# A change to a kernel

A Trainium2 kernel in raw Bass. Each change is traced through the code before it is run; then its result is given, and at the end why.

## The inputs

From the reference program:

~~~python
D_MODEL = 1024
BATCH = 1
SEQ = 256
DEPTH = 2
HEAD_DIM = 64
RET_DIM = D_MODEL // 4
RET_HEADS = RET_DIM // HEAD_DIM
RET_CHUNK = 128
SSD_DIM = D_MODEL // 2
SSD_HEADS = SSD_DIM // HEAD_DIM
SSD_GROUPS = 2
SSD_STATE = 64
SSD_CONV = 4
SSD_CHUNK = 128
SSD_CONV_DIM = SSD_DIM + 2 * SSD_GROUPS * SSD_STATE
SWA_DIM = D_MODEL // 4
SWA_HEADS = SWA_DIM // HEAD_DIM
SWA_KV_HEADS = 2
SWA_KV_DIM = SWA_KV_HEADS * HEAD_DIM
WINDOW = 128
REL_BUCKETS = 32
REL_MAX_DIST = WINDOW
MIX_DIM = RET_DIM + SSD_DIM + SWA_DIM
IN_SIZES = (RET_DIM, RET_DIM, RET_DIM, RET_DIM,
            SSD_DIM, SSD_CONV_DIM, SSD_HEADS,
            SWA_DIM, SWA_KV_DIM, SWA_KV_DIM)
IN_DIM = sum(IN_SIZES)
D_FF = 2816
N_EXPERTS = 8
TOP_K = 2
D_FF_EXPERT = 3584
N_DENSE = (DEPTH + 1) // 2
N_MOE = DEPTH // 2
DEEPNORM_ALPHA = (2 * DEPTH) ** 0.25
DEEPNORM_BETA = (8 * DEPTH) ** -0.25
LN_EPS = 1e-5
CHUNK = 64
N_MEM = 256
MLSTM_HEADS = 4
MLSTM_WIDTH = D_MODEL
QKV_BLOCK = 4
MLSTM_CONV = 4
def setup_inputs(seed=0):
    out = dict(first_inputs(seed))
    for name, value in second_inputs(seed + 1).items():
        if name != "x":
            out[name + "_2"] = value
    return out
def setup_inputs(seed=0):
    import zlib
    import numpy as np
    out = dict(_drawn_inputs(seed))
    spreads = {}
    factors = {'conv_b': 3.517,
     'ssd_norm_w': 2.783,
     'sinks': 7.304,
     'router_b': 4.965,
     'ml_conv_b_2': 3.308,
     'ml_norm_g_2': 6.043,
     'ml_skip_2': 8.0,
     'cv_ln_g_2': 4.883,
     'cv_ln_b_2': 5.718,
     'cv_b_pw_2': 3.518,
     'norm_x_2': 8.0,
     'norm_mem_2': 8.0,
     'norm_ffn_2': 2.706,
     'ffn_b_up_2': 2.691,
     'ffn_dw_b_2': 2.776,
     'final_norm_2': 2.786}
    for name, (base, spread) in spreads.items():
        noise = np.random.default_rng([zlib.crc32(name.encode()), seed]).standard_normal(out[name].shape)
        drawn = base * np.exp(spread * noise) if base else spread * noise
        out[name] = __import__('jax').numpy.asarray(drawn.astype(out[name].dtype))
    for name, factor in factors.items():
        out[name] = (out[name] * factor).astype(out[name].dtype)
    return out
~~~

## The kernel

This version passes the check below. Parts that the changes do not touch are left out, as marked.

~~~python
import math
import numpy as np
import concourse.bass as bass
from concourse import mybir
from contextlib import ExitStack
F32 = mybir.dt.float32
F32R = mybir.dt.float32r
I32 = mybir.dt.int32
ACT = mybir.ActivationFunctionType
ALU = mybir.AluOpType
AX = mybir.AxisListType.X
AP = bass.AP
D = 1024
# ... lines 14 to 26 left out
C_DEC, C_BD, C_LOW, C_IOT, C_HOT = 800, 1824, 1856, 1920, 2048
# ... lines 28 to 56 left out
def param_rows(A):
    two = lambda nm: (nm + "0", nm + "1")
    rows = [(("c",), 8, A["c"].rearrange("a (r q) -> (a r) q", q=128))]
# ... lines 60 to 65 left out
    for nm, r, key in (("norm_mix", 8, "norm_mix_2"), ("b_in", 48, "b_in_2"), ("ml_conv_b", 8, "ml_conv_b_2"),
# ... lines 67 to 70 left out
        rows.append((two(nm), r, A[key].rearrange("l (r q) -> (l r) q", q=128)))
    for nm, r, key in (("ml_conv_w", 32, "ml_conv_w_2"), ("cv_dw_w", 248, "cv_dw_w_2"), ("ffn_dw_w", 132, "ffn_dw_w_2")):
        rows.append((two(nm), r, A[key].rearrange("l k (r q) -> (l k r) q", q=128)))
    return rows
# ... lines 75 to 151 left out
    def up(self, *step):
        self.n += self.unit
        self.total = max(self.total, self.n)
        if step:
            assert self.at.setdefault(step, self.n) == self.n, step
        return self.sem, self.unit
# ... lines 158 to 169 left out
def view(ap, *dims):
    return AP(ap.tensor, ap.offset, [list(ap.ap[0])] + [list(d) for d in dims])
# ... lines 172 to 174 left out
def emit_program(nc, ctx, A, out):
    signals = []
    def sig(name, unit=1):
        signals.append(Signal(ctx.enter_context(nc.semaphore(name)), unit))
        return signals[-1]
# ... lines 180 to 186 left out
    X = sb("X", [128, 2, D])
    CST = sb("CST", [128, C_HOT])
    PC = sb("PC", [128, 12 * 128])
    AR = sb("AR", [128, ARENA])
    MOD = sb("MOD", [128, 2, 48])
# ... lines 192 to 229 left out
    relb = sm(4)
    SMT = sm(256)
    HSC, HSH = sm(8), sm(8)
    FLAG = sm(1).bitcast(I32)
    cst0, cst, hot, xin, small = sig("cst0", 16), sig("cst", 16), sig("hot", 16), sig("xin", 16), sig("small", 16)
    par0, par, par_late = sig("par0", 16), sig("par", 16), sig("par_late", 16)
# ... lines 236 to 241 stand in the diff
    raw = [sig(f"raw{i}", 16) for i in range(NRAW + 6)]
    ada_in = [sig(f"ada{i}", 16) for i in range(6)]
    hi, lo, used = sig("hi"), sig("lo"), sig("used")
    pe_fm, act_fm, dve_fm, act_ev, pe_tm = sig("pe_fm"), sig("act_fm"), sig("dve_fm"), sig("act_ev"), sig("pe_tm")
    pe_front, act_front, dve_front = sig("pe_front"), sig("act_front"), sig("dve_front")
    pe_ada, dve_ada = sig("pe_ada"), sig("dve_ada")
    pe_mix, act_mix, dve_mix, pool_mix = sig("pe_mix"), sig("act_mix"), sig("dve_mix"), sig("pool_mix")
    pe_res, act_res, dve_res = sig("pe_res"), sig("act_res"), sig("dve_res")
    act_ffn, dve_ffn = sig("act_ffn"), sig("dve_ffn")
    pe_moe, act_moe, dve_moe = sig("pe_moe"), sig("act_moe"), sig("dve_moe")
    pe_two, act_two, dve_two, pool_two = sig("pe_two"), sig("act_two"), sig("dve_two"), sig("pool_two")
    pool_rs = sig("pool_rs")
    pe_rest, act_rest, dve_rest = sig("pe_rest"), sig("act_rest"), sig("dve_rest")
    rest_in = [sig("rest_in0", 16), sig("rest_in1", 16)]
    rows = param_rows(A)
# ... lines 257 to 262 left out
    for names, r, src in rows:
# ... lines 264 to 287 left out
    def modc(l, part, c):
        return MOD[:, l, 8 * part + c:8 * part + c + 1]
    mem_cols, early_cols = nc.dram_tensor("scr_mem", [128, 2048], F32), nc.dram_tensor("scr_keys", [5, 128, 512], F32)
# ... lines 291 to 299 left out
    ring, slot_of, before, held = [0, 1], [], [], {}
# ... lines 301 to 331 left out
    def load(s, i):
        if before[i] is not None:
            s.wait_ge(*(used if before[i] in whole else lo)(last_use.get(before[i], before[i])))
        elif slot_of[i] in (2, 3):
            s.wait_ge(*dve_ada("step", ADA1 - 1))
            s.wait_ge(*pe_ada("sum", 2))
        elif slot_of[i] == NRAW + 4:
            s.wait_ge(*dve_ada("step", 7))
        if i == CH["mf"][0]:
            s.wait_ge(*mem_out.all())
        if slot_of[i] == NRAW and before[i] is None:
            s.wait_ge(*dve_res("z", 1, 0, 1))
# ... lines 344 to 354 left out
    def split_lo_half(v, part):
# ... lines 356 to 363 left out
        else:
            z.then_inc(*dve_fm.up("half", i))
# ... lines 366 to 391 left out
    def mm_down(t, i, LH, LL, banks, first, last, finished=None):
# ... lines 393 to 424 left out
    def pe_gemm_fm(t, key, H, L, banks, ready):
        for j, i in enumerate(CH[key]):
# ... lines 427 to 430 left out
            if j == 0:
                for q in range(4):
                    t.wait_ge(*ready(q))
# ... lines 434 to 439 left out
    def pe_gemm_tm(t, key, H, L, banks, ready, between=None):
        for j, i in enumerate(CH[key]):
# ... lines 442 to 446 left out
            t.wait_ge(*ready(j))
            if between and j == 2:
                t.wait_ge(*lo(CH[key][3]))
                t.wait_ge(*ready(3))
# ... lines 451 to 455 left out
    def pe_gemm_blk(t, key, j, H, L, banks, ready):
        i = CH[key][j]
        t.wait_ge(*lo(i))
        t.wait_ge(*ready(2 * j + 1))
# ... lines 460 to 471 left out
    def pe_to_fm(t, tag, src, banks, half=None, order=(0, 1, 2, 3), ready=None):
        for n, cp in enumerate(order):
            b = banks[cp % len(banks)]
            if n >= len(banks):
                t.wait_ge(*dve_fm(tag, "lo", order[n - len(banks)]))
            if half and cp % 2 == 0:
                t.wait_ge(*half(cp // 2))
            if ready:
                t.wait_ge(*ready(cp))
# ... lines 481 to 505 left out
    def act_fm_scaled(a, tag, banks, H, scale, order=(0, 1, 2, 3)):
# ... lines 507 to 512 left out
    def dve_fm_scaled(v, tag, banks, H, L, scale, order=(0, 1, 2, 3)):
        for cp in order:
# ... lines 515 to 522 left out
            z.then_inc(*dve_fm.up(tag, "lo", cp))
    def act_fm_biased(a, tag, banks, func, scale, bias, cols=XF):
# ... lines 525 to 530 left out
    def dve_fm_biased(v, tag, H, L, cols=XF, amid=None):
        for cp in range(4):
# ... lines 533 to 536 left out
            v.tensor_copy(H[:, cs, :], cols[:, cs, :]).then_inc(*dve_fm.up())
            v.wait_ge(*dve_fm.last())
            v.tensor_tensor(L[:, cs, :], cols[:, cs, :], H[:, cs, :].bitcast(F32), ALU.subtract).then_inc(
                *dve_fm.up(tag, "lo", cp))
    def act_to_fm(a, tag, H, cols):
        for cp in range(4):
            a.wait_ge(*dve_fm(tag, "xf", cp))
            a.activation(H[:, 2 * cp:2 * cp + 2, :], cols[:, 2 * cp:2 * cp + 2, :], ACT.Copy).then_inc(*act_fm.up(tag, cp))
    def dve_lo_fm(v, tag, H, L, cp, cols):
        v.wait_ge(*act_fm(tag, cp))
        v.tensor_tensor(L[:, 2 * cp:2 * cp + 2, :], cols[:, 2 * cp:2 * cp + 2, :],
                        H[:, 2 * cp:2 * cp + 2, :].bitcast(F32), ALU.subtract).then_inc(*dve_fm.up(tag, "lo", cp))
    def pool_rsqrt(g, dst, src, eps, *step):
        g.tensor_scalar(dst, src, eps, None, ALU.add).then_inc(*pool_rs.up())
        g.wait_ge(*pool_rs.last())
        g.tensor_tensor(dst, dst, view(MHALF, [0, dst.shape[1]]), ALU.pow).then_inc(*pool_rs.up(*step))
    def act_softplus(a, sa, sv, tmps, *step, between=None):
# ... lines 554 to 557 left out
        a.activation(tt, tt, ACT.Exp, scale=-1.0).then_inc(*sa.up(*step, "exp"))
# ... lines 559 to 562 left out
    def dve_softplus(v, sa, sv, dst, src, sign, tmps, *step, between=(None, None)):
# ... lines 564 to 587 left out
        v.scalar_tensor_tensor(dst, x, 0.0, w, ALU.max, ALU.add).then_inc(*sv.up(*step))
# ... lines 589 to 595 left out
        last, stage_m = {}, [[], [], []]
# ... lines 597 to 617 left out
    def ada_load(s, m):
        n, parts, sl, slot, prev, _ = ADA[m]
        l, q, _ = ADA_SUM[n]
        k, c0, cols = parts[0]
        if prev is not None:
            s.wait_ge(*dve_ada("step", prev))
        elif m == ADA1:
            s.wait_ge(*dve_res("z", 0, 0, 1))
        o, r = 128 * q + c0, 128 * len(parts)
        s.dma_start(slot.rearrange("p (c n) -> p c n", n=cols) if len(parts) > 1 else slot,
                    A["w_ada"][l][128 * k:128 * k + r, o:o + cols].rearrange("(c p) n -> p c n", p=128) if len(parts) > 1
                    else A["w_ada"][l][128 * k:128 * k + r, o:o + cols]).then_inc(*ada_in[sl].up(m))
    def ada_step(v, m):
        n, parts, sl, slot, _, before_ = ADA[m]
        v.wait_ge(*ada_in[sl](m))
        for i, (k, c0, cols) in enumerate(parts):
# ... lines 634 to 639 left out
            else:
                v.wait_ge(*(dve_ada.last() if i else dve_ada("step", before_)))
                z = v.scalar_tensor_tensor(o, src, pcol("c", k), o, ALU.mult, ALU.add)
            z.then_inc(*(dve_ada.up("step", m) if i + 1 == len(parts) else dve_ada.up()))
    def pe_ada_sum(t, n, bank, at=0):
        t.wait_ge(*dve_ada("step", ADA_OF[n]))
# ... lines 646 to 648 left out
    def dve_ada_sum(v, n, bank, at=0):
        l, q0, r = ADA_SUM[n]
        v.wait_ge(*pe_ada("sum", n))
        z = v.tensor_tensor(MOD[:, l, q0:q0 + r], PS[:, bank, at:at + r], pcols(f"b_ada{l}", r, q0), ALU.add)
        for q in (8, 16, 32, 40):
            if q0 <= q < q0 + r:
                z.then_inc(*dve_ada.up())
                v.wait_ge(*dve_ada.last())
                z = v.tensor_scalar(MOD[:, l, q:q + 8], MOD[:, l, q:q + 8], 1.0, None, ALU.add)
        z.then_inc(*dve_ada.up("mod", n))
# ... lines 659 to 669 left out
    def pe_front_program(t):
# ... lines 671 to 688 left out
        for m, n in ((5, 6), (6, 5)):
            t.wait_ge(*dve_ada("step", m))
# ... lines 691 to 698 left out
    scr = nc.dram_tensor("scr_bias", [4, 128, 384], F32)
    def act_front_program(a):
        for n, (tile, dst, src) in enumerate(row_dmas):
            if tile == 0:
                a.dma_start(dst, src).then_inc(*(par0 if n else c_in).up())
        a.dma_start(POSI, A["positions"]).then_inc(*small.up())
        o = 0
        for src, n in ((A["dt_bias"], 16), (A["a_log"], 16), (A["d_skip"], 16), (A["sinks"], 8), (A["router_b"], 8),
                       (A["ml_b_gate_2"], 16)):
            a.dma_start(SROW[:, o:o + n], AP(src.tensor, src.offset, [[n, 1], [1, n]])).then_inc(*small.up())
            o += n
        for tile, dst, src in row_dmas:
            if tile:
                a.dma_start(dst, src).then_inc(*par.up())
# ... lines 713 to 729 left out
    def act_rotary(a):
        a.wait_ge(*pool_mix("angle"))
        a.activation(SIN, ang, ACT.Sin).then_inc(*act_front.up("sin"))
        a.activation(COS, ang, ACT.Sin, scale=0.5).then_inc(*act_front.up("cos"))
# ... lines 734 to 736 left out
    def act_bias_in(a):
        a.wait_ge(*bias_out.all())
        scr0 = scr[0, 0:1, 0:1]
        for h in range(4):
            a.dma_start(BT[:, h, :], AP(scr0.tensor, h * 128 * 384 + 127, [[383, 128], [1, 256]])).then_inc(*bias_in.up())
# ... lines 742 to 780 left out
    def act_late_params(a, n):
        if n == 0:
            a.wait_ge(*dve_fm(("f", 0), "lo", 3))
            a.dma_start(WR[:, :, :], A["router_w"][0].rearrange("(c p) n -> p c n", p=128)).then_inc(*misc.up())
        for dst, src in late_dmas[n::7]:
            a.dma_start(dst, src).then_inc(*par_late.up())
# ... lines 787 to 799 left out
    def pe_rows(t, tag, cols, bank=0):
        for h in range(2):
            turn(t, [(PS[:, bank + h, 128 * c:128 * c + 128], view(cols[:, 4 * h + c:4 * h + c + 1], [0, 128]))
                     for c in range(4)]).then_inc(*pe_res.up("rows", tag, h))
    def act_rows(a, tag, dst, bank=0):
        for h in range(2):
            a.wait_ge(*pe_res("rows", tag, h))
            a.activation(dst[:, 512 * h:512 * h + 512], PS[:, bank + h, :], ACT.Copy).then_inc(*act_res.up("rows", tag, h))
    LNR = ar(2048, 2, 1024)
    GB = ar(4096, 1024)
    TT = ar(0, 2, 1024)
    LG1, LB1 = ar(8960, 1024), ar(13056, 1024)
    def sp_gains(s, l, j):
        for q, nm in enumerate(("ln_g", "ln_b")):
            if (l, j, q) == (1, 0, 1):
# ... lines 815 to 822 stand in the diff
            for nb in range(2):
# ... lines 824 to 830 stand in the diff
                if q == 3:
                    normal(0)
                v.wait_ge(*bank_done(key, q))
                v.tensor_tensor(TT[:, k, ns], PS[:, 4 + q, :], GB[:, ns], ALU.mult).then_inc(*dve_res.up("tt", l, j, q))
                v.wait_ge(*dve_res.last())
                v.scalar_tensor_tensor(X[:, k, ns], X[:, k, ns], ALPHA, TT[:, k, ns], ALU.mult, ALU.add).then_inc(
                    *dve_res.up())
                v.wait_ge(*dve_res.last())
                v.bn_stats(STT[:, k, 6 * nb:6 * nb + 6], X[:, k, ns]).then_inc(*dve_res.up())
                if q == 0 and behind_first:
                    behind_first()
            v.wait_ge(*dve_res.last())
            v.bn_aggr(MV[:, k, :], STT[:, k, 0:12]).then_inc(*dve_res.up("var", l, j, k))
        between()
        normal(1)
    def dve_gains(v, l, j, k):
        v.wait_ge(*dve_res("z", l, j, 1))
        v.wait_ge(*gains(l, j, 1))
        v.tensor_tensor(X[:, k, :], X[:, k, :], LNR[:, 0, :], ALU.mult).then_inc(*dve_res.up())
        v.wait_ge(*dve_res.last())
        v.tensor_tensor(X[:, k, :], X[:, k, :], LNR[:, 1, :], ALU.add).then_inc(*dve_res.up("x", l, j, k))
    def dve_combine(v, l, j):
        nl, sc, sh = ((0, 32, 24), (1, 8, 0), (1, 32, 24))[2 * l + j]
        v.tensor_tensor(HSC, pcols(f"ln_g{l}{j}", 8), MOD[:, nl, sc:sc + 8], ALU.mult)
        v.tensor_tensor(HSH, pcols(f"ln_b{l}{j}", 8), MOD[:, nl, sc:sc + 8], ALU.mult).then_inc(*dve_res.up())
        v.wait_ge(*dve_res.last())
        v.tensor_tensor(HSH, HSH, MOD[:, nl, sh:sh + 8], ALU.add).then_inc(*dve_res.up("combined", l, j))
# ... lines 858 to 878 left out
    def pe_mixer1(t, l):
# ... lines 880 to 884 left out
        else:
            pe_rows_to_fm(t, ("h", 1), X, lambda tt, nb: dve_res("z" if tt else "z0", 0, 1, nb),
                          lambda cp: act_fm("mem", MEM_BANKS.index(cp)))
        ready = lambda q: dve_fm(("h", l), "lo", q)
        rows = lambda j, k: pe_gemm_blk(t, f"in{l}r{j}", k, X1H, X1L, [0, 1], ready)
        def turn_x(c):
            if c > 1:
                t.wait_ge(*act_mix("xs", l, c - 2))
            turn(t, [(PS[:, 4 + c % 2, 128 * tt:128 * tt + 128], XC1[:, c, 128 * tt:128 * tt + 128])
                     for tt in range(2)]).then_inc(*pe_mix.up("xs", l, c))
        def turn_qk(cp):
            t.wait_ge(*dve_mix("lg", l, 2 * cp))
            turn(t, [(PS[:, 6 + cp, 256 * ci + 128 * tt:256 * ci + 128 * tt + 128],
                      R[:, tt, 128 * (2 * cp + ci):128 * (2 * cp + ci) + 128])
                     for ci in range(2) for tt in range(2)]).then_inc(*pe_mix.up("qt", l, cp))
        def ret_scores(h):
# ... lines 901 to 903 left out
            t.matmul(PS[:, b, 256:384], QT1[pr, 2 + ch, 128:256], QT1[pr, ch, 128:256], start=True, stop=True).then_inc(
                *pe_mix.up("ret", l, h))
        def logits(h):
# ... lines 907 to 915 left out
            t.matmul(PS[:, b, 128:384], QK[pr, h // 2, 128:256], QK[pr, kc, :], start=True, stop=True).then_inc(
                *pe_mix.up("lg", l, h))
        def decay(h):
# ... lines 919 to 923 left out
            t.matmul(PS[:, b, 128:256], col(1), tri, start=False, stop=True).then_inc(*pe_mix.up("e8", l, h))
        def turn_probs(h):
# ... lines 926 to 928 left out
            if h == 1 and l == 0:
                t.wait_ge(*dve_ada("mod", 1))
            if h > 1:
                t.wait_ge(*act_mix("pt", l, h - 2))
            turn(t, [(PS[:, b, 128 * i:128 * i + 128], LG[:, h, 128 * i:128 * i + 128]) for i in range(3)]).then_inc(
                *pe_mix.up("pt", l, h))
        def cb(g):
# ... lines 936 to 938 left out
            t.matmul(PS[:, 4 + g, 256:384], XC1[pr, 4, 128:256], XC1[pr, 5, 128:256], start=True, stop=True).then_inc(
                *pe_mix.up("cb", l, g))
# ... lines 941 to 943 left out
        t.wait_ge(*dve_fm("half", chunks[0]))
        for q in range(4):
            t.wait_ge(*ready(q))
# ... lines 947 to 953 left out
        def turn_dt():
            t.wait_ge(*act_ev(f"in{l}dt", 0))
            turn(t, [(PS[:, 3, 8 * k:8 * k + 8], FDT[0:8, 128 * k:128 * k + 128]) for k in range(2)]).then_inc(
                *pe_mix.up("dt", l))
# ... lines 958 to 968 left out
        pe_gemm_fm(t, f"in{l}q", X1H, X1L, [6], ready)
# ... lines 970 to 973 left out
        t.matmul(PS[:, 3, 8:16], tri, AA[:, 8:16], start=False, stop=True).then_inc(*pe_mix.up("cs", l))
        pe_gemm_fm(t, f"in{l}k", X1H, X1L, [7], ready)
        pe_gemm_fm(t, f"in{l}v", X1H, X1L, [2], ready)
        t.wait_ge(*act_ev(f"in{l}k", 0))
        t.matmul(PS[:, 7, 0:256], swap, QK[:, 2, :], start=True, stop=True).then_inc(*pe_mix.up("ks", l))
# ... lines 979 to 982 left out
        rows(0, 0)
        t.wait_ge(*act_ev(f"in{l}v", 0))
        turn(t, [(PS[:, 2, 128 * k:128 * k + 128], FV[:, 128 * k:128 * k + 128]) for k in range(2)]).then_inc(
            *pe_mix.up("v", l))
# ... lines 987 to 990 left out
        rows(0, 1)
# ... lines 992 to 996 left out
        rows(1, 0)
# ... lines 998 to 1002 left out
        rows(1, 1)
# ... lines 1004 to 1008 left out
        rows(2, 0)
# ... lines 1010 to 1018 left out
        rows(2, 1)
# ... lines 1020 to 1029 left out
        z.then_inc(*pe_mix.up("inner", l))
# ... lines 1031 to 1036 left out
        z.then_inc(*pe_mix.up("pv", l))
        def turn_mix(cp):
            t.wait_ge(*dve_mix(("swa", "retout", "ssd", "ssd")[cp], l))
            turn(t, [(PS[:, MIX_BANKS[cp], 256 * ci + 128 * tt:256 * ci + 128 * tt + 128],
                      R[:, tt, 128 * (2 * cp + ci):128 * (2 * cp + ci) + 128])
                     for ci in range(2) for tt in range(2)]).then_inc(*pe_fm.up(("mix", l), cp))
        def y(k):
# ... lines 1044 to 1047 left out
                if k:
                    z = t.matmul(o, E8[:, h, 256:384], xv(1), start=False, stop=True)
            z.then_inc(*pe_mix.up("y", l, k))
        def out_rows(n):
            i = CH[f"out{l}"][n]
            t.wait_ge(*lo(i))
            t.wait_ge(*dve_fm(("mix", l), "lo", n))
# ... lines 1055 to 1062 stand in the diff
        turn_mix(0)
        y(1)
        turn_mix(1)
# ... lines 1066 to 1085 stand in the diff
            t.wait_ge(*dve_fm(("mix", l), "lo", 2 + n))
        mm_down_pair(t, pair, lambda n, c: X2H[:, 4 + 2 * n + c, :], lambda n, c: X2L[:, 4 + 2 * n + c, :], [4, 5, 6, 7],
                     f"out{l}").then_inc(*used.up(pair[1]))
    SQR = ar(10770, 2, 512)
    FIRST_BANKS = [4, 5, 0, 1]
    MIX_BANKS = (2, 3, 0, 1)
    LGB = (6, 3, 7, 2)
    def act_mixer1(a, l):
        def rows(j, dst, fn):
            a.wait_ge(*used(CH[f"in{l}r{j}"][1]))
            for k in range(2):
                a.activation(dst[:, k, :], PS[:, k, :], fn).then_inc(*act_ev.up(f"in{l}r{j}", k))
# ... lines 1098 to 1105 left out
        def ev_xs(c):
            a.wait_ge(*pe_mix("xs", l, c))
# ... lines 1108 to 1111 left out
        def probs(h):
            a.wait_ge(*pe_mix("pt", l, h))
# ... lines 1114 to 1118 left out
            a.wait_ge(*pool_mix("pad", l))
            ev_x(0)
        if l == 0:
            a.wait_ge(*dve_ada("mod", 0))
            act_fm_biased(a, ("h", 0), FIRST_BANKS, ACT.Identity, lambda c: modc(0, 1, c), lambda c: modc(0, 0, c))
        else:
# ... lines 1125 to 1130 stand in the diff
            split_hi(a)
        a.wait_ge(*used(CH[f"in{l}dt"][0]))
        a.activation(FDT[0:8, :], PS[0:8, 6, 0:256], ACT.Copy).then_inc(*act_ev.up(f"in{l}dt", 0))
        split_hi(a)
        a.wait_ge(*pe_mix("dt", l))
        a.activation(AVD[:, :, 128:136], PS[:, 3, 0:16].rearrange("p (k n) -> p k n", k=2),
# ... lines 1137 to 1157 left out
        a.wait_ge(*pe_mix("ks", l))
# ... lines 1159 to 1162 left out
        a.wait_ge(*pe_mix("v", l))
# ... lines 1164 to 1168 left out
        rows(0, R[:, :, 0:512], ACT.Copy)
        split_hi(a)
        for cp in range(2):
            a.wait_ge(*pe_mix("qt", l, cp))
            a.activation(QT1[:, 2 * cp:2 * cp + 2, :], PS[:, 6 + cp, :].rearrange("p (c n) -> p c n", c=2),
                         ACT.Copy).then_inc(*act_mix.up("qt", l, cp))
        rows(1, R[:, :, 512:1024], ACT.Copy)
# ... lines 1176 to 1185 left out
        probs(0)
        probs(1)
        decay(1)
        split_hi(a)
        probs(2)
        probs(3)
# ... lines 1192 to 1197 stand in the diff
            for g in range(2):
                z = a.activation(SQR[:, k, 256 * g:256 * g + 256], XS[:, k, 256 * g:256 * g + 256], ACT.Square,
                                 scale=1.0 / 16, accum_out=m4[:, 2 * k + g:2 * k + g + 1])
            z.then_inc(*act_mix.up("ssdvar", l, k))
        mixed = lambda *cps: act_fm_scaled(a, ("mix", l), MIX_BANKS, X2H, lambda c: pcol(f"ssd_norm{l}", c - 4) if c > 3 else None,
                                           cps)
        mixed(0)
        squares(0)
        mixed(1)
# ... lines 1207 to 1218 stand in the diff
        side = [0]
        def ada_half():
            if l == 0:
                ada_step(v, 8 + side[0])
                side[0] += 1
        def ada():
# ... lines 1225 to 1241 left out
        def ret_decay(h):
            b, dec = 6 + h % 2, CST[:, C_DEC + 256 * h:C_DEC + 256 * h + 256]
            v.wait_ge(*pe_mix("ret", l, h))
# ... lines 1245 to 1247 left out
        def logits(h):
            b = LGB[h]
            v.wait_ge(*pe_mix("lg", l, h))
# ... lines 1251 to 1253 left out
        def decay(h):
            b = 4 + h % 2
            v.wait_ge(*pe_mix("e8", l, h))
# ... lines 1257 to 1259 left out
        def gate(g):
            v.wait_ge(*pe_mix("cb", l, g))
# ... lines 1262 to 1264 left out
            z.then_inc(*dve_mix.up("gate", l, g))
        def rotate():
            rq = R[:, :, 0:512].rearrange("p t (h x d) -> p t h x d", h=8, x=2)
            tmp = [ar(o, 2, 8, 32) for o in (3072, 3584, 4096, 15650)]
            every = lambda tab: AP(tab.tensor, tab.offset, [list(tab.ap[0]), [32, 2], [0, 8], [1, 32]])
# ... lines 1270 to 1272 left out
            v.wait_ge(*pe_mix("v", l))
            if l == 1:
                v.wait_ge(*dve_res("x", 0, 1, 1))
# ... lines 1276 to 1305 left out
        v.wait_ge(*pe_mix("cs", l))
# ... lines 1307 to 1368 left out
        gate(0)
        gate(1)
        v.wait_ge(*pe_mix("inner", l))
# ... lines 1372 to 1383 left out
        def gated(k):
            v.wait_ge(*pe_mix("y", l, k))
# ... lines 1386 to 1391 left out
        v.wait_ge(*pe_mix("pv", l))
# ... lines 1393 to 1422 left out
        def in_wait():
            if l == 0:
                dve_ada_sum(v, 2, 5)
                v.wait_ge(*dve_ada("mod", 2))
# ... lines 1427 to 1434 left out
    PD = ar(4096, 2, 4, 258)
    CV = ar(6160, 2, 4, 256)
    def pe_ffn(t, key, tag, free_g, free_u, done, before_end, paired=False):
        n = 0
        for p in range(N_PAIRS + 1):
            if p < N_PAIRS:
                for half, nm in ((0, "g"), (1, "u")):
                    i, b = CH[key + nm][p], (p % 2) * 2 + half
                    first = key == "ffn" and p + half == 0
                    t.wait_ge(*(dve_fm("half", i) if first else lo(i)))
                    if p > 1:
                        t.wait_ge(*(free_u(p - 2) if half else free_g(p - 2)))
                    if p + half == 0:
                        for q in range(4):
                            t.wait_ge(*dve_fm(tag, "lo", q))
# ... lines 1450 to 1488 left out
    def sp_memory(s):
        s.wait_ge(*dve_ada("step", len(ADA) - 1))
# ... lines 1491 to 1497 left out
    def pe_memory(t):
        t.wait_ge(*dve_two("normed", 1, "mem"))
        t.wait_ge(*act_res("rows", (0, 1), 1))
# ... lines 1501 to 1516 left out
    def act_memory_cols(a, tag, l, arrived, cols):
        a.wait_ge(*arrived)
        for c in range(8):
            z = a.activation(cols[:, c, :], cols[:, c, :], ACT.Copy, scale=pcol(f"norm_mem{l}", c))
# ... lines 1521 to 1523 left out
    def pe_key_part(t, i, cols, bank, nb, cs):
        w = raw_cols(i)
        for c in cs:
            z = t.matmul(PS[:, bank, 256 * nb:256 * nb + 256], w[:, c, 128 * nb:128 * nb + 128], cols[:, c, :],
                         start=(c == 0), stop=(c == 7))
        return z
    def pe_keys_begun(t, i, cols, bank, n):
        t.wait_ge(*raw[slot_of[i]](i))
        pe_key_part(t, i, cols, bank, 0, range(8))
        return pe_key_part(t, i, cols, bank, 1, range(n))
    def pe_keys_ended(t, i, cols, bank, n):
        pe_key_part(t, i, cols, bank, 1, range(n, 8)).then_inc(*used.up(i))
    def pe_keys(t, i, cols, bank):
        pe_keys_begun(t, i, cols, bank, 8).then_inc(*used.up(i))
# ... lines 1538 to 1555 left out
    def pe_ffn1(t):
# ... lines 1557 to 1562 left out
        def before_end(q):
            if q == 2:
                t.wait_ge(*dve_ada("mod", 5))
# ... lines 1566 to 1568 left out
                pe_rows(t, (0, 1), MOD[:, 0, 40:48])
# ... lines 1570 to 1572 left out
        pe_rows_to_fm(t, ("f", 0), X, lambda tt, nb: dve_res("z" if tt else "z0", 0, 0, nb), amid=last_sum)
        pe_ffn(t, "ffn", ("f", 0), lambda p: act_ffn("ffn", "silu", p) if p not in (2, 5) else dve_ada("mod", 3 + p // 3),
               lambda p: dve_ffn("ffn", "hid", p), done, before_end, True)
    def act_ffn1(a):
        a.wait_ge(*dve_res("combined", 0, 0))
        act_fm_biased(a, ("f", 0), [0, 1, 2, 3], ACT.Identity, lambda c: HSC[:, c:c + 1], lambda c: HSH[:, c:c + 1])
# ... lines 1579 to 1647 left out
    GB2, LG2, LB2 = ar(14080, 1024), ar(15104, 1024), CST[:, C_DEC:C_DEC + 1024]
    CMP, CM2 = ar(9984, 2, 8, 8), ar(10112, 2, 8, 8)
    SCR, SHR = ar(12032, 1024), ar(13056, 1024)
# ... lines 1651 to 1656 left out
    def pe_router(t):
        t.wait_ge(*act_two("memory", "router"))
        i, cols = CH["ek"][0], raw_cols(CH["mf"][0])
        t.wait_ge(*raw[slot_of[i]](i))
        t.wait_ge(*dve_res("tt", 1, 0, 1))
        pe_key_part(t, i, cols, 5, 0, range(4))
        def turn_rows(tt):
            for cp in range(4):
                if tt:
                    t.wait_ge(*act_moe("xf", 0, cp))
                if cp % 2 == 0:
                    t.wait_ge(*dve_res("z" if tt else "z0", 1, 0, cp // 2))
# ... lines 1669 to 1671 left out
        def logits(k):
            for c in range(8):
                if k and c < 4:
                    t.wait_ge(*dve_moe("xf", 1, c // 2))
                elif k:
                    t.wait_ge(*act_moe("xf", 1, c // 2))
# ... lines 1678 to 1684 stand in the diff
        t.wait_ge(*misc.all())
        t.wait_ge(*pool_mix("wide"))
        logits(0)
        logits(1).then_inc(*pe_moe.up("logits"))
        pe_key_part(t, i, cols, 5, 1, range(4))
        t.wait_ge(*dve_moe("picked"))
# ... lines 1691 to 1695 left out
        pe_key_part(t, i, cols, 5, 1, range(4, 8)).then_inc(*used.up(i))
    def act_router(a):
        a.wait_ge(*dve_res("combined", 1, 0))
        for tt in range(2):
            for cp in range(2 * tt, 4):
                a.wait_ge(*pe_moe("xf", tt, cp))
                for ci in range(2):
                    c = 2 * cp + ci
                    z = a.activation(XFR[:, c, 128 * tt:128 * tt + 128], PS[:, cp, 256 * ci + 128 * tt:256 * ci + 128 * tt + 128],
                                     ACT.Identity, bias=HSH[:, c:c + 1], scale=HSC[:, c:c + 1])
# ... lines 1706 to 1708 left out
        a.activation(FIRST, HSC[:, 0:1], ACT.Silu)
    def dve_router(v):
        v.wait_ge(*dve_res("combined", 1, 0))
        for cp in range(2):
            v.wait_ge(*pe_moe("xf", 1, cp))
            for ci in range(2):
                c = 2 * cp + ci
                z = v.tensor_scalar(XFR[:, c, 128:256], PS[:, cp, 256 * ci + 128:256 * ci + 256], HSC[:, c:c + 1],
                                    HSH[:, c:c + 1], ALU.mult, ALU.add)
            z.then_inc(*dve_moe.up("xf", 1, cp))
        def rows(half, op):
            ns = slice(512 * half, 512 * half + 512)
            for k in range(2):
                if op == ALU.mult:
                    z = v.tensor_tensor(HM[:, k, ns], X[:, k, ns], SCR[:, ns], ALU.mult)
# ... lines 1724 to 1730 stand in the diff
        v.wait_ge(*pe_moe("logits"))
        v.tensor_tensor(LGT, PS[:, 4, 0:256].rearrange("p (k n) -> p k n", k=2)[:, :, 0:8], view(rbias, [0, 2], [1, 8]),
                        ALU.add).then_inc(*dve_moe.up())
        v.wait_ge(*dve_moe.last())
        mine, other = view(LGT, [8, 2], [1, 8], [0, 8]), view(LGT, [8, 2], [0, 8], [1, 8])
        low = view(CST[:, C_LOW:C_LOW + 64], [0, 2], [8, 8], [1, 8])
# ... lines 1737 to 1749 left out
        rows(0, ALU.add).then_inc(*dve_moe.up("hm", 0))
# ... lines 1751 to 1756 left out
        rows(1, ALU.mult).then_inc(*dve_moe.up())
        v.wait_ge(*dve_moe.last())
        rows(1, ALU.add).then_inc(*dve_moe.up("hm", 1))
# ... lines 1760 to 1773 left out
    def act_bias_row(a):
        a.wait_ge(*dve_moe("hm", 1))
        a.dma_start(LB1, AP(A["ln_b"].tensor, A["ln_b"].offset + 2 * D, [[0, 128], [1, D]])).then_inc(*bias_row.up())
    def act_scaled_bias(a):
        a.wait_ge(*bias_row.all())
        a.activation(LB1, LB1, ACT.Copy, scale=ALPHA).then_inc(*act_moe.up("bias"))
# ... lines 1780 to 1808 left out
    def act_high_rows(a, x, p):
# ... lines 1810 to 1814 left out
        a.activation(quarter(YH), HM[:, :, 256 * p:256 * p + 256], ACT.Copy).then_inc(*act_moe.up("rows", x, p))
    def dve_low_rows(v, x, p):
        v.wait_ge(*act_moe("rows", x, p))
        v.tensor_tensor(quarter(YL), HM[:, :, 256 * p:256 * p + 256], quarter(YH).bitcast(F32),
                        ALU.subtract).then_inc(*dve_moe.up("rows", x, p))
    def pe_gather_pair(t, x, p):
        t.wait_ge(*dve_moe("places", x))
        t.wait_ge(*dve_moe("rows", x, p))
# ... lines 1823 to 2107 left out
                split_lo(v)
                split_lo(v)
                if b == 0:
                    dve_y(v, x - 1)
    def dve_y(v, x):
        if x > 0:
            v.wait_ge(*pe_moe("scatter", x - 1, 3))
# ... lines 2115 to 2120 stand in the diff
    def act_y(a, x):
        for nb, ns in y_parts(x):
            a.wait_ge(*dve_moe("y", x, nb))
            a.activation(YH[:, ns], YE[:, ns], ACT.Copy).then_inc(*act_moe.up("yhi", x, nb))
    def dve_y_lo(v, x):
        for nb, ns in y_parts(x):
# ... lines 2127 to 2135 left out
    def dve_last_norm(v):
        for k in range(2):
# ... lines 2138 to 2141 left out
            z.then_inc(*dve_res.up())
            v.wait_ge(*dve_res.last())
            v.bn_aggr(MV[:, k, :], STT[:, k, 0:12]).then_inc(*dve_res.up("var", 1, 1, k))
        v.wait_ge(*gains(1, 1, 1))
        for k in range(2):
            v.wait_ge(*dve_res("var", 1, 1, k))
# ... lines 2148 to 2150 left out
            z.then_inc(*dve_res.up("centred", k))
            v.wait_ge(*pool_rs("res", 1, 1, k))
            v.wait_ge(*dve_res("centred", k))
            for nb in range(2):
                ns = slice(512 * nb, 512 * nb + 512)
                v.scalar_tensor_tensor(X[:, k, ns], X[:, k, ns], RS[:, k:k + 1], LB2[:, ns], ALU.mult,
                                       ALU.add).then_inc(*dve_res.up("x", 1, 1, 2 * k + nb))
    def pool_last_norm(g):
        for k in range(2):
            g.wait_ge(*dve_res("var", 1, 1, k))
# ... lines 2161 to 2249 left out
    def dve_rest_body(v):
        for x in range(NEXP):
# ... lines 2252 to 2259 left out
            v.tensor_tensor(Y1, Y1, GB2, ALU.mult).then_inc(*dve_rest.up("y", x))
# ... lines 2261 to 2300 left out
    def act_small(a, m):
        l, j, i = m // 15, m % 15 // 4, m % 15 % 4
        if j < 3:
# ... lines 2304 to 2306 left out
            a.dma_start(view(AR[i::4, WF_AT[l] + 32 * j:WF_AT[l] + 32 * j + 1], [96, 8], [1, 32]),
                        AP(w.tensor, w.offset + 8 * 1024 * (3 * l + j), [[32, 32], [1024, 8], [1, 32]])).then_inc(
# ... lines 2309 to 2326 left out
    def act_squares(a, src, scratch, ready, *step, amid=None):
        for q in range(4):
# ... lines 2329 to 2331 left out
            a.wait_ge(*ready(q))
            z = a.activation(scratch(k, ns), src[:, k, ns], ACT.Square, scale=1.0 / 32, accum_out=SQ[:, q:q + 1])
        z.then_inc(*act_two.up("square", *step))
    def pool_rms(g, *step, dst=RS):
        g.wait_ge(*act_two("square", *step))
        g.tensor_tensor(dst, view(SQ, [2, 2]), view(SQ[:, 1:2], [2, 2]), ALU.add).then_inc(*pool_rs.up())
# ... lines 2338 to 2357 left out
    def pe_layer2(t, l):
        ready = lambda tag: lambda q: dve_fm((tag, l), "lo", q)
# ... lines 2360 to 2583 left out
    def act_layer2(a, l):
        places = fm_places(l)
        def ev_bias(key, j, dst, func, name, off, pad=0):
# ... lines 2587 to 2600 left out
        def ev_qkv(j, cp, dst):
            a.wait_ge(*pe_two("qkv", j, cp, l))
            a.activation(dst, PS[:, 2 + cp % 2, :].rearrange("p (c n) -> p c n", c=2), ACT.Copy).then_inc(
# ... lines 2604 to 2612 left out
        def first_taps(j):
            a.wait_ge(*dve_two("glu", j, l))
            for c in (2 * j, 2 * j + 1):
                z = a.activation(UC[:, c, :], UP[:, c, 0:256], ACT.Identity, bias=pcol(f"cv_dw_b{l}", c),
                                 scale=pcol(f"cv_dw_w{l}", c))
# ... lines 2618 to 2631 left out
        def ev_m(j):
            ev_bias(f"in2{l}m", j, XM, ACT.Identity, f"b_in{l}", 0, 3)
            a.wait_ge(*act_ev(f"in2{l}m", j))
            for c in (2 * j, 2 * j + 1):
                z = a.activation(XC[:, c, :], XM[:, c, 0:256], ACT.Identity, bias=pcol(f"ml_conv_b{l}", c),
                                 scale=pcol(f"ml_conv_w{l}", c))
# ... lines 2638 to 2789 left out
    def dve_layer2(v, l):
# ... lines 2791 to 2922 left out
        for cp in range(4):
# ... lines 2924 to 2930 left out
            v.tensor_tensor(XC[:, 2 * cp:2 * cp + 2, :], XC[:, 2 * cp:2 * cp + 2, :], SZ2[:, 2 * cp:2 * cp + 2, :],
                            ALU.mult).then_inc(*dve_fm.up(("ht", l), "xf", cp))
# ... lines 2933 to 3036 left out
        for p in range(N_PAIRS):
            for q in range(2):
                v.wait_ge(*act_ffn(key, "pad", p, q))
                for ci in range(2):
                    c = 22 * q + 2 * p + ci
                    s_, dst = PD[:, p % 2, 2 * q + ci, :], CV[:, p % 2, 2 * q + ci, :]
# ... lines 3043 to 3065 left out
    def act_final(a):
        def scaled(k):
            a.wait_ge(*pool_rs("rms", "final", k))
            a.wait_ge(*dve_two("gained", k, 1))
            a.activation(XN[:, k, 512:1024], XN[:, k, 512:1024], ACT.Copy, scale=RS[:, k:k + 1]).then_inc(
# ... lines 3071 to 3137 left out
    def pool_residual(g, l, j):
        for k in range(2):
            g.wait_ge(*dve_res("var", l, j, k))
            pool_rsqrt(g, RS[:, k:k + 1], MV[:, k, 1:2], LN_EPS, "res", l, j, k)
    def gpsimd_program(g):
# ... lines 3143 to 3146 left out
        for l in range(2):
            g.wait_ge(*dve_fm(("h", l), "lo", 3))
# ... lines 3149 to 3157 left out
    def gpsimd_program2(g):
        pool_last_norm(g)
        for l in range(2):
            pool_rms(g, "mix", l)
            g.wait_ge(*dve_fm(("n1", l), "lo", 3))
# ... lines 3163 to 3170 left out
            g.wait_ge(*dve_fm(("nf", l), "lo", 3))
# ... lines 3172 to 3175 left out
    def sp_stream(s, first, last):
        for i in range(first, last):
            for l in range(2):
                if i == (moe_first if l else CH["out0"][3] + 3):
                    s.wait_ge(*dve_fm(("mix", l), "lo", 3))
# ... lines 3181 to 3193 left out
            if i == CH["ffnd"][10] + 7:
                s.wait_ge(*dve_res("x", 0, 0, 1))
# ... lines 3196 to 3211 left out
    def sync_program2(s):
        sp_stream(s, moe_last + 6, len(plan))
        s.wait_ge(*dve_two("attx", 3, 1))
        s.dma_start(FN, AP(A["final_norm_2"].tensor, A["final_norm_2"].offset, [[0, 128], [1, D]])).then_inc(*fin_in.up())
# ... lines 3216 to 3275 left out
def kernel(**inputs):
# ... lines 3277 to 3280 left out
    for name in _INS:
        a = np.ascontiguousarray(inputs[name])
        arrays[f"in_{name}_dram"] = a
        A[name] = nc.dram_tensor(f"in_{name}_dram", a.shape, mybir.dt.from_np(a.dtype), kind="ExternalInput").ap()
    a = constants()
    arrays["in_cst_dram"] = a
    A["cst"] = nc.dram_tensor("in_cst_dram", a.shape, mybir.dt.float32, kind="ExternalInput").ap()
# ... lines 3288 to 3291 left out
~~~

## The check

Each version is built for the chip and then run in the instruction-level simulator with its race detector on. The run must end, and the outputs must be finite and agree with the reference within bounds. A version can fail by a data race, a semaphore race, a deadlock, NaN or inf, wrong values, a read of memory that it has not written, or a refusal by the build. The simulator fills memory that was never written with NaN and refuses most reads of bytes that still belong to an earlier tile.

## Change 1, to the kernel above

~~~diff
--- before.py
+++ after.py
@@ -236,6 +236,7 @@
     bias_row = sig("bias_row", 16)
     c_in, one_in = sig("c_in", 16), sig("one_in", 16)
     misc, bias_out, bias_in = sig("misc", 16), sig("bias_out", 16), sig("bias_in", 16)
+    cols_out, cols_in = sig("cols_out", 16), sig("cols_in", 16)
     gains, mem_in, mem_out, mf_in, keys_out, keys_in, small_in, fin_in, stored = (
         sig("gains", 16), sig("mem_in", 16), sig("mem_out", 16), sig("mf_in", 16), sig("keys_out", 16), sig("keys_in", 16), sig("small_in", 16), sig("fin_in", 16),
         sig("stored", 16))
@@ -815,8 +816,20 @@
                 break
             s.dma_start((LG2, LB2)[q] if l + j == 2 else LG1 if l else LNR[:, q, :], AP(A[nm].tensor, A[nm].offset + (2 * l + j) * D, [[0, 128], [1, D]])).then_inc(
                 *gains.up(l, j, q))
+    ROW_OF = {(1, 0): 0, "gate": 1, "scale": 2, "shift": 3}
+    mod_rows = nc.dram_tensor("scr_mod", [4, D], F32)
+    def act_columns_out(a, tag, cols, ready):
+        a.wait_ge(*ready)
+        a.dma_start(mod_rows[ROW_OF[tag]].rearrange("(c p) -> p c", p=128), cols).then_inc(*cols_out.up(tag))
+    def act_rows_in(a, tag, dst):
+        row = mod_rows[ROW_OF[tag]:ROW_OF[tag] + 1, :]
+        a.wait_ge(*cols_out(tag))
+        a.dma_start(dst, AP(row.tensor, row.offset, [[0, 128], [1, D]])).then_inc(*cols_in.up(tag))
     def act_residual(a, l, j):
-        act_rows(a, (l, j), GB)
+        if l == 1:
+            act_rows_in(a, (1, 0), GB)
+        else:
+            act_rows(a, (l, j), GB)
     def dve_residual(v, l, j, key, between, behind_first=None):
         def normal(k):
             v.wait_ge(*pool_rs("res", l, j, k))
@@ -824,7 +837,7 @@
                 xs = X[:, k, 512 * nb:512 * nb + 512]
                 v.tensor_scalar(xs, xs, MV[:, k, 0:1], RS[:, k:k + 1], ALU.subtract, ALU.mult).then_inc(
                     *dve_res.up("z" if k else "z0", l, j, nb))
-        v.wait_ge(*act_res("rows", (l, j), 1))
+        v.wait_ge(*(cols_in((1, 0)) if l == 1 else act_res("rows", (l, j), 1)))
         for k in range(2):
             for nb in range(2):
                 ns, q = slice(512 * nb, 512 * nb + 512), 2 * k + nb
@@ -1055,8 +1068,9 @@
             mm_down(t, i, lambda c: X2H[:, 2 * n + c, :], lambda c: X2L[:, 2 * n + c, :], [4, 5, 6, 7], n == 0,
                     False).then_inc(*used.up(i))
         t.wait_ge(*act_ev(f"in{l}r2", 1))
-        t.wait_ge(*dve_ada("mod", 4 if l else 1))
-        pe_rows(t, (l, 0), MOD[:, l, 16:24])
+        if l == 0:
+            t.wait_ge(*dve_ada("mod", 1))
+            pe_rows(t, (l, 0), MOD[:, l, 16:24])
         t.wait_ge(*dve_mix("gate", l, 1))
         y(0)
         keep_clock(t, 2, 3)
@@ -1066,20 +1080,11 @@
         t.wait_ge(*dve_mix("gated", l, 1))
         t.wait_ge(*act_mix("qt", l, 1))
         out_rows(0)
-        t.wait_ge(*act_res("rows", (l, 0), 1))
+        if l == 0:
+            t.wait_ge(*act_res("rows", (l, 0), 1))
         turn_mix(2)
         turn_mix(3)
-        if l == 1:
-            t.wait_ge(*dve_fm(("mix", 1), "lo", 1))
-            t.wait_ge(*dve_res("combined", 1, 0))
-            pe_rows(t, "scale", HSC, 2)
         out_rows(1)
-        if l == 1:
-            t.wait_ge(*dve_fm(("mix", 1), "lo", 3))
-            pe_rows(t, "shift", HSH)
-            t.wait_ge(*act_res("rows", "shift", 1))
-            t.wait_ge(*dve_ada("mod", 5))
-            pe_rows(t, "gate", MOD[:, 1, 40:48])
         pair = CH[f"out{l}"][2:]
         for n in range(2):
             t.wait_ge(*lo(pair[n]))
@@ -1125,6 +1130,8 @@
             a.wait_ge(*dve_res("combined", 0, 1))
             act_fm_biased(a, ("h", 1), [0, 1, 2, 3], ACT.Identity, lambda c: HSC[:, c:c + 1], lambda c: HSH[:, c:c + 1])
         if l == 1:
+            act_columns_out(a, (1, 0), MOD[:, 1, 16:24], dve_ada("mod", 4))
+            act_columns_out(a, "gate", MOD[:, 1, 40:48], dve_ada("mod", 5))
             split_hi(a)
         else:
             act_bias_out(a)
@@ -1192,6 +1199,9 @@
         a.activation(R[:, :, 768:1024], R[:, :, 768:1024], ACT.Silu).then_inc(*act_mix.up("rg", l))
         rows(2, SZ, ACT.Silu)
         act_residual(a, l, 0)
+        if l == 1:
+            act_columns_out(a, "scale", HSC, dve_res("combined", 1, 0))
+            act_columns_out(a, "shift", HSH, dve_res("combined", 1, 0))
         split_hi(a)
         def squares(k):
             a.wait_ge(*dve_mix("gated", l, k))
@@ -1207,12 +1217,12 @@
         squares(1)
         mixed(2, 3)
         if l == 1:
-            act_rows(a, "scale", SCR, 2)
+            act_rows_in(a, "scale", SCR)
+            act_rows_in(a, "shift", SHR)
+            act_rows_in(a, "gate", GB2)
         split_hi(a)
         if l == 1:
             act_memory_cols(a, "router", 0, raw[slot_of[CH["mf"][0]]](CH["mf"][0]), raw_cols(CH["mf"][0]))
-            act_rows(a, "shift", SHR)
-            act_rows(a, "gate", GB2)
         split_hi(a)
         split_hi(a)
     def dve_mixer1(v, l):
@@ -1678,7 +1688,7 @@
                 z = t.matmul(PS[:, 4, 128 * k:128 * k + 128], XFR[:, c, 128 * k:128 * k + 128], WRP[:, 8 * c:8 * c + 128],
                              start=(c == 0), stop=(c == 7))
             return z
-        t.wait_ge(*act_res("rows", "gate", 1))
+        t.wait_ge(*dve_fm(("mix", 1), "lo", 3))
         turn_rows(0)
         pe_key_part(t, i, cols, 5, 0, range(4, 8))
         turn_rows(1)
@@ -1724,7 +1734,7 @@
                 else:
                     z = v.tensor_tensor(HM[:, k, ns], HM[:, k, ns], SHR[:, ns], ALU.add)
             return z
-        v.wait_ge(*act_res("rows", "shift", 1))
+        v.wait_ge(*cols_in("shift"))
         v.wait_ge(*dve_res("z", 1, 0, 1))
         rows(0, ALU.mult).then_inc(*dve_moe.up())
         split_lo(v)
@@ -2115,6 +2125,8 @@
         for nb in range(2):
             ns = slice(512 * nb, 512 * nb + 512)
             v.wait_ge(*(pe_moe("lastdown") if (x, nb) == (7, 0) else used(CH[f"moe{x}d"][13])))
+            if x == 0:
+                v.wait_ge(*cols_in("gate"))
             v.tensor_tensor(YE[:, ns], PS[:, 5 + nb, :], GB2[:, ns], ALU.mult).then_inc(*dve_moe.up("y", x, nb))
     def y_parts(x):
         return ((0, slice(0, 512)), (1, slice(512, 1024))) if x == 7 else ((1, slice(0, 1024)),)
~~~

### Trace

1. Hunks in order.
 - Hunk 1 adds DMA semaphores `cols_out` and `cols_in`, unit 16.
 - Hunk 2 adds DRAM `mod_rows` [4, 1024] and two helpers, both issuing DMAs from ACT. `act_residual` for l = 1 now loads GB by DMA.
 - Hunk 3: `dve_residual` waits `cols_in((1, 0))` for l = 1.
 - Hunks 4 and 5 remove from PE, for l = 1, the broadcasts of MOD 16:24, HSC, HSH and MOD 40:48 and their waits.
 - Hunks 6 and 7 add four column stores on ACT.
 - Hunk 8 adds row loads to SCR, SHR and GB2 and removes three ACT evictions.
 - Hunk 9: `pe_router` waits mix "lo" 3. Hunk 10: `dve_router` waits `cols_in("shift")`. Hunk 11: `dve_y` waits `cols_in("gate")` for x = 0.

2. Are the store and the load addressed alike? `mod_rows[ROW_OF[tag]].rearrange("(c p) -> p c", p=128)` gives a destination [128, 8] with steps 1 and 128. The source is `MOD[:, 1, 16:24]`, `MOD[:, 1, 40:48]`, HSC or HSH, each [128, 8]. Element (p, c) goes to row offset 128c + p: c = 0 fills 0..127, c = 3 fills 384..511, c = 7 fills 896..1023. The load has offset 1024·ROW and pattern [[0, 128], [1, 1024]], so all 128 partitions read the whole row. The old broadcast put feature 128·(4h + c) + p at the same column. Values agree. The rows are ROW_OF 0, 1, 2, 3, with no overlap. The store's last dimension is strided, one descriptor per element, so 1024 elements over 16 engines is 64 data descriptors each, far below 65,535. Source and destination are F32 and neither is PSUM, so an ACT-issued DMA is allowed.

3. Do the stores read finished columns? The first waits `dve_ada("mod", 4)`, the same event that guarded `MOD[:, l, 16:24]` on PE. The gate store waits `dve_ada("mod", 5)`, also as on the removed PE path. HSC and HSH wait `dve_res("combined", 1, 0)`, and that increment is on the addition to HSH. The operations in `dve_combine` are in DVE order and the final one follows `dve_res.last()`. The sources are ready.

4. Semaphore values follow from `self.n += self.unit`. On ACT for l = 1 the stores are emitted as (1, 0), gate, scale, shift, so `cols_out` takes 16, 32, 48, 64. The loads are emitted as (1, 0), scale, shift, gate, so `cols_in` takes 16, 32, 48, 64. The waits are `cols_out((1, 0))` ≥ 16, `cols_out("scale")` ≥ 48, `cols_out("shift")` ≥ 64, `cols_out("gate")` ≥ 32; and `cols_in((1, 0))` ≥ 16, `cols_in("shift")` ≥ 48, `cols_in("gate")` ≥ 64. The names are all registered.

5. Can the wait for 16 on `cols_out` be met by something other than the first store? The lines are:
 `act_columns_out(a, (1, 0), MOD[:, 1, 16:24], dve_ada("mod", 4))`
 `act_columns_out(a, "gate", MOD[:, 1, 40:48], dve_ada("mod", 5))`
 The only wait between them is on DVE; none is on `cols_out`. Both stores may be in flight together. In "DMA: Bandwidth & Descriptors", the Trainium skill states that a DMA's 16 arrives in pieces from separate engines, that completion is not FIFO per issuing engine, and that two in-flight DMAs sharing one semaphore can satisfy a threshold before the first has landed. With 15 increments from store (1, 0) and one from gate the value is 16, while one engine's share of row 0 is unwritten. The load into GB then has no guarantee. The long stretch of ACT work before that load makes this unlikely in time but is no ordering.

6. The scale and shift stores give a closer case. They are issued back to back, both after the same `combined` event. `act_rows_in(a, "scale", SCR)` waits for 48. If the first two stores are complete (32), 15 increments of scale and one of shift reach 48 with part of row 2 missing. The wait for shift is at 64, the total, which needs every store. It comes after the scale load has been issued, so it cannot protect that load.

7. Does `cols_in` escape this? The loads of shift (48) and gate (64) are adjacent. Before gate there is only `cols_out("gate")` ≥ 32, already passed, since the preceding wait on that semaphore was 64. `dve_router` has `v.wait_ge(*cols_in("shift"))`, value 48, then reads SCR and later SHR. Completions so far of 32, plus 15 from shift and one from gate, release it while part of SHR is missing. So different increments can meet that wait. The final wait for gate at 64 is the total and is sound. `cols_in((1, 0))` ≥ 16 is also exposed: ACT never waits for the first load before issuing scale, and DVE passing its wait is not a condition for that issue.

8. Does the passing code use shared DMA semaphores the same way? `bias_out.all()`, `misc.all()` and `bias_row.all()` wait for totals. In `sp_gains` the printed consumers wait `gains(l, j, 1)`, the later of the pair. Rotating loads have one signal per slot in `raw`, `ada_in` and `rest_in`. The intermediate waits in steps 5 to 7, with later DMAs already issued, are a different pattern from these.

9. Do the removed PE waits expose PSUM? The old `act_res("rows", (l, 0), 1)` protected banks 0 and 1 before turns into them. For l = 1 no rows occupy those banks now, and `act_ev(f"in{l}r2", 1)` still precedes `turn_mix(2)`. The router's banks 0 to 3 were last read by the mix evictions; `t.wait_ge(*dve_fm(("mix", 1), "lo", 3))` covers the last quarter. The banks are not a finding.

10. Could ACT's earlier wait for `combined` deadlock? It now precedes `squares(0)` and `mixed(0)`, whereas PE waited after mix "lo" 1. The call to `dve_combine(v, 1, 0)` is in left-out lines. If it follows DVE work needing `squares(0)` or `mixed(0)`, a cycle exists; the printed lines do not settle it. The earlier tenants of SCR, SHR and GB2 are likewise in left-out lines.

11. Ranking: the firm fault is the sharing of `cols_out` and `cols_in` by DMAs in flight while thresholds of 16 and 48 are waited for. The detector is expected to report it as a semaphore race, first at `cols_out((1, 0))`. A deadlock through the early `combined` wait is the second possibility, and a data race over the arena the third.

Verdict before the run: it fails with a semaphore race (chance of passing: 10 in 100).

### Result

The version was refused by the build.

~~~text
ValueError: Your last dimension for scr_mod ap.ap=[[1, 128], [128, 8]] isn't contiguous! This results in O(n) DMAs for 1 element each. Fix or silence with `dma_start(..., allow_slow_non_contiguous=True)` or `with nc.allow_non_contiguous_dma(reason=...)`, which add [1, 1] padding
  line 3249, in emit_program: scalar_program(nc.scalar)
  line 3133, in scalar_program: act_mixer1(a, 1)
  line 1133, in act_mixer1: act_columns_out(a, (1, 0), MOD[:, 1, 16:24], dve_ada("mod", 4))
  line 823, in act_columns_out: a.dma_start(mod_rows[ROW_OF[tag]].rearrange("(c p) -> p c", p=128), cols).then_inc(*cols_out.up(tag))
~~~

## Trying a fix

The message refuses the destination of the first column store on ACT. `rearrange("(c p) -> p c", p=128)` gives [[1, 128], [128, 8]]: its last dimension steps 128 elements, so every element is its own transfer. Hunk 2 set this off, and all four stores share it. Partition p holds 8 adjacent values, so storing them at 8p + c is contiguous, and so is the row load. Feature 128c + p then sits at column 8p + c. A strided load would only move the slip, so the printed DVE readers of GB, SCR, SHR and GB2 must take steps [1, n], [8, 128]. The patch also mends the shared counters of steps 5 to 7, restores the removed ordering after `pe_mix("pv", l)` for GB, and moves the `combined` wait of step 10 to where ACT formerly waited for the scale rows.

~~~diff
--- before.py
+++ after.py
@@ -237,5 +237,7 @@
     c_in, one_in = sig("c_in", 16), sig("one_in", 16)
     misc, bias_out, bias_in = sig("misc", 16), sig("bias_out", 16), sig("bias_in", 16)
-    cols_out, cols_in = sig("cols_out", 16), sig("cols_in", 16)
+    COL_TAGS = ((1, 0), "gate", "scale", "shift")
+    cols_out = {tag: sig(f"cols_out{i}", 16) for i, tag in enumerate(COL_TAGS)}
+    cols_in = {tag: sig(f"cols_in{i}", 16) for i, tag in enumerate(COL_TAGS)}
     gains, mem_in, mem_out, mf_in, keys_out, keys_in, small_in, fin_in, stored = (
         sig("gains", 16), sig("mem_in", 16), sig("mem_out", 16), sig("mf_in", 16), sig("keys_out", 16), sig("keys_in", 16), sig("small_in", 16), sig("fin_in", 16),
@@ -821,11 +823,16 @@
     def act_columns_out(a, tag, cols, ready):
         a.wait_ge(*ready)
-        a.dma_start(mod_rows[ROW_OF[tag]].rearrange("(c p) -> p c", p=128), cols).then_inc(*cols_out.up(tag))
+        a.dma_start(mod_rows[ROW_OF[tag]].rearrange("(p c) -> p c", c=8), cols).then_inc(*cols_out[tag].up(tag))
+    def by_feature(row, c0=0, n=8):
+        return view(row[:, c0:c0 + 1], [1, n], [8, 128])
+    def folded(x):
+        return x.rearrange("p (c q) -> p c q", q=128)
     def act_rows_in(a, tag, dst):
         row = mod_rows[ROW_OF[tag]:ROW_OF[tag] + 1, :]
-        a.wait_ge(*cols_out(tag))
-        a.dma_start(dst, AP(row.tensor, row.offset, [[0, 128], [1, D]])).then_inc(*cols_in.up(tag))
+        a.wait_ge(*cols_out[tag](tag))
+        a.dma_start(dst, AP(row.tensor, row.offset, [[0, 128], [1, D]])).then_inc(*cols_in[tag].up(tag))
     def act_residual(a, l, j):
         if l == 1:
+            a.wait_ge(*pe_mix("pv", l))
             act_rows_in(a, (1, 0), GB)
         else:
@@ -838,5 +845,5 @@
                 v.tensor_scalar(xs, xs, MV[:, k, 0:1], RS[:, k:k + 1], ALU.subtract, ALU.mult).then_inc(
                     *dve_res.up("z" if k else "z0", l, j, nb))
-        v.wait_ge(*(cols_in((1, 0)) if l == 1 else act_res("rows", (l, j), 1)))
+        v.wait_ge(*(cols_in[(1, 0)]((1, 0)) if l == 1 else act_res("rows", (l, j), 1)))
         for k in range(2):
             for nb in range(2):
@@ -845,5 +852,8 @@
                     normal(0)
                 v.wait_ge(*bank_done(key, q))
-                v.tensor_tensor(TT[:, k, ns], PS[:, 4 + q, :], GB[:, ns], ALU.mult).then_inc(*dve_res.up("tt", l, j, q))
+                prod, part, gate_row = TT[:, k, ns], PS[:, 4 + q, :], GB[:, ns]
+                if l == 1:
+                    prod, part, gate_row = folded(prod), folded(part), by_feature(GB, 4 * nb, 4)
+                v.tensor_tensor(prod, part, gate_row, ALU.mult).then_inc(*dve_res.up("tt", l, j, q))
                 v.wait_ge(*dve_res.last())
                 v.scalar_tensor_tensor(X[:, k, ns], X[:, k, ns], ALPHA, TT[:, k, ns], ALU.mult, ALU.add).then_inc(
@@ -1200,7 +1210,4 @@
         rows(2, SZ, ACT.Silu)
         act_residual(a, l, 0)
-        if l == 1:
-            act_columns_out(a, "scale", HSC, dve_res("combined", 1, 0))
-            act_columns_out(a, "shift", HSH, dve_res("combined", 1, 0))
         split_hi(a)
         def squares(k):
@@ -1218,4 +1225,6 @@
         mixed(2, 3)
         if l == 1:
+            act_columns_out(a, "scale", HSC, dve_res("combined", 1, 0))
+            act_columns_out(a, "shift", HSH, dve_res("combined", 1, 0))
             act_rows_in(a, "scale", SCR)
             act_rows_in(a, "shift", SHR)
@@ -1731,9 +1740,10 @@
             for k in range(2):
                 if op == ALU.mult:
-                    z = v.tensor_tensor(HM[:, k, ns], X[:, k, ns], SCR[:, ns], ALU.mult)
+                    z = v.tensor_tensor(folded(HM[:, k, ns]), folded(X[:, k, ns]), by_feature(SCR, 4 * half, 4), ALU.mult)
                 else:
-                    z = v.tensor_tensor(HM[:, k, ns], HM[:, k, ns], SHR[:, ns], ALU.add)
+                    z = v.tensor_tensor(folded(HM[:, k, ns]), folded(HM[:, k, ns]), by_feature(SHR, 4 * half, 4), ALU.add)
             return z
-        v.wait_ge(*cols_in("shift"))
+        v.wait_ge(*cols_in["scale"]("scale"))
+        v.wait_ge(*cols_in["shift"]("shift"))
         v.wait_ge(*dve_res("z", 1, 0, 1))
         rows(0, ALU.mult).then_inc(*dve_moe.up())
@@ -2127,6 +2137,7 @@
             v.wait_ge(*(pe_moe("lastdown") if (x, nb) == (7, 0) else used(CH[f"moe{x}d"][13])))
             if x == 0:
-                v.wait_ge(*cols_in("gate"))
-            v.tensor_tensor(YE[:, ns], PS[:, 5 + nb, :], GB2[:, ns], ALU.mult).then_inc(*dve_moe.up("y", x, nb))
+                v.wait_ge(*cols_in["gate"]("gate"))
+            v.tensor_tensor(folded(YE[:, ns]), folded(PS[:, 5 + nb, :]), by_feature(GB2, 4 * nb, 4),
+                            ALU.mult).then_inc(*dve_moe.up("y", x, nb))
     def y_parts(x):
         return ((0, slice(0, 512)), (1, slice(512, 1024))) if x == 7 else ((1, slice(0, 1024)),)
@@ -2270,5 +2281,5 @@
                 v.tensor_tensor(H1, H1, PS[:, 1, :], ALU.mult).then_inc(*dve_rest.up("hid", x, b_))
             v.wait_ge(*act_rest("y", x))
-            v.tensor_tensor(Y1, Y1, GB2, ALU.mult).then_inc(*dve_rest.up("y", x))
+            v.tensor_tensor(folded(Y1), folded(Y1), by_feature(GB2), ALU.mult).then_inc(*dve_rest.up("y", x))
             for q in range(4):
                 k, ns = q // 2, slice(512 * (q % 2), 512 * (q % 2) + 512)
~~~

Both sides of each store now end in a step of 1, and each of the eight DMAs has a semaphore that only it raises. For half nb the readers cover 4nb + c + 8p, at most 1023, in the old feature order. New risks are six more semaphores, a reader of GB2 in left-out lines that still expects plain order, and an earlier tenant of SCR, SHR or GB2 whose last use the removed PE waits covered. The last two weigh most. Chance of passing: 62 in 100.

The patched version passed the check.

The run confirms that the contiguous stores and the readers' new order build and agree with the reference; it was not made on a chip. The patch cures the fault: a store has 128 runs of 8 values. It gives up the plain feature order in the four rows. The `pe_mix("pv", l)` wait guards against a hazard in left-out lines, the later `combined` wait only against the deadlock that step 10 supposed. Neither they nor the split semaphores were tested alone.

## Why change 1 failed

The rule that decides is the builder's, known here from the message: in raw Bass a `dma_start` is refused when its last dimension isn't contiguous (here a step of 128), unless `allow_slow_non_contiguous=True` or `nc.allow_non_contiguous_dma` permits otherwise. On its page "DMA: Bandwidth & Descriptors" the Trainium skill gives the cost, one descriptor per element, and the remedy of rearranging. Before the change PE broadcast these columns and ACT evicted them from PSUM, so no DMA had to change their order.

On a chip. The build refuses this version, so no program exists and nothing reaches a chip.

The trace in hindsight. Step 2 held the deciding fact, "The store's last dimension is strided, one descriptor per element", then tested only the descriptor limit, the dtype and PSUM, and concluded that "an ACT-issued DMA is allowed". Whether the builder accepts that shape was not asked, so step 11 and the verdict named a semaphore race where the build refused the version.

The findings of steps 5 to 7 are sound by the skill page they cite, but the build stopped before any race could be looked for. The patched version gives each row its own pair of semaphores. Step 10's deadlock was not reached either, and the patched version moves that wait later. Step 10 named the earlier tenants of SCR, SHR and GB2 but not those of GB, whose load had also lost its place behind PE's program order; the patched version waits for `pe_mix("pv", l)` there.

To carry over. When a change to a raw Bass kernel adds a DMA through a DRAM view, rearranged or built by hand, write out its [step, count] pairs and see whether the last dimension is strided; if it is, and nothing in the code permits a non-contiguous DMA, expect the build to refuse it before weighing races, and ask whether the data can be stored in the order in which each partition holds it, with the readers taking the stride.
